# A change to a kernel

A Trainium2 kernel in raw Bass. Each change is traced through the code before it is run; then its result is given, and at the end why.

## The inputs

From the reference program:

~~~python
D_MODEL = 1024
BATCH = 1
SEQ = 256
DEPTH = 1
MOBA_HEADS = 8
MOBA_HEAD_DIM = 64
MOBA_BLOCK = 256
MOBA_TOPK = 3
MOBA_Q_CHUNK = 64
RG_WIDTH = D_MODEL
RG_BLOCKS = 16
RG_BLOCK_DIM = RG_WIDTH // RG_BLOCKS
RG_CONV = 4
RG_C = 8.0
RG_A_MIN = 0.9
RG_A_MAX = 0.999
DIFF_HEADS = 4
DIFF_HEAD_DIM = 64
DIFF_Q_BLOCK = 128
D_FF = 2816
FFN_CONV = 3
N_BRANCHES = 3
RMS_EPS = 1e-6
MOBA_WIDTH = MOBA_HEADS * MOBA_HEAD_DIM
DIFF_QK_WIDTH = DIFF_HEADS * 2 * DIFF_HEAD_DIM
DIFF_V_WIDTH = DIFF_HEADS * 2 * DIFF_HEAD_DIM
IN_WIDTHS = (MOBA_WIDTH, MOBA_WIDTH, MOBA_WIDTH, DIFF_QK_WIDTH, DIFF_QK_WIDTH, DIFF_V_WIDTH, RG_WIDTH, RG_WIDTH, N_BRANCHES * D_MODEL)
IN_COLS = sum(IN_WIDTHS)
_first_inputs = first_inputs
_narrow_inputs = first_inputs
DEPTH_2 = 2
POOL_WINDOWS = (2, 4, 8, 16)
N_POOL_GROUPS = 4
POOL_GROUP_DIM = D_MODEL // 16
POOL_WIDTH = N_POOL_GROUPS * POOL_GROUP_DIM
HEAD_DIM = 64
N_Q_HEADS = D_MODEL // 128
N_KV_HEADS = 2
GROUP = N_Q_HEADS // N_KV_HEADS
def setup_inputs(seed=0):
    out = dict(first_inputs(seed))
    for name, value in second_inputs(seed + 1).items():
        if name != "x":
            out[name + "_2"] = value
    return out
def setup_inputs(seed=0):
    import zlib
    import numpy as np
    out = dict(_drawn_inputs(seed))
    spreads = {}
    factors = {'pool_scale_2': 3.643, 'attn_sinks_2': 8.0}
    for name, (base, spread) in spreads.items():
        noise = np.random.default_rng([zlib.crc32(name.encode()), seed]).standard_normal(out[name].shape)
        drawn = base * np.exp(spread * noise) if base else spread * noise
        out[name] = jnp.asarray(drawn.astype(out[name].dtype))
    for name, factor in factors.items():
        out[name] = (out[name] * factor).astype(out[name].dtype)
    return out
~~~

## The kernel

This version passes the check below. Parts that the changes do not touch are left out, as marked.

~~~python
import math
from contextlib import ExitStack
import numpy as np
import concourse.bass as bass
from concourse import mybir
P = 128
S = 256
DM = 1024
KT = DM // P
HD = 64
FF = 2816
FT = FF // P
# ... lines 13 to 25 left out
def unit_table():
    units, start = [], {}
    def phase(name, array, tiles, parts):
        start[name] = len(units)
        for t in range(tiles):
            at = 0
            for n in parts:
                units.append((array, t, at, n))
# ... lines 34 to 45 left out
    return units, start
UNITS, START = unit_table()
# ... lines 48 to 65 left out
def constants():
# ... lines 67 to 74 left out
    for g, w in enumerate((2, 4, 8, 16)):
# ... lines 76 to 86 left out
def schedule():
# ... lines 88 to 90 left out
    b = START["win1"]
# ... lines 92 to 116 left out
    for l in range(LAYERS2):
        b = START[f"win2{l}"]
# ... lines 119 to 131 left out
    b = START["win1"]
    for i, name in enumerate(("prepare_scalars", "prepare_turns", "prepare_angles", "prepare_sines", "prepare_series",
# ... lines 134 to 140 left out
def build(nc, args, out):
# ... lines 142 to 144 left out
    with ctx:
# ... lines 146 to 169 left out
        tmp = sb("tmp", [P, 4, S])
        acc = sb("acc", [P, 2, S])
        stats = sb("stats", [P, 10])
        small = sb("small", [P, 96])
        with ExitStack() as one:
            u1 = sb("u1", [P, 72, S], stack=one)
# ... lines 176 to 179 left out
        dev = sb("dev", [P, KT, S])
# ... lines 181 to 206 left out
        square_sums, dev_sums, shift_sum = ps_misc[:, 0:2], ps_score[:, 0:2], ps_stat[:, 0:S]
# ... lines 208 to 221 left out
        squared, dve_squared, summed, rooted, inverted, spread = (
            sem(n) for n in ("squared", "dve_squared", "summed", "rooted", "inverted", "spread"))
        normed, x_hi, x_lo = sem("normed"), sem("x_hi"), sem("x_lo")
        res_new = sem("res_new")
        shift_ready, centred, dev_squared, scaled = (sem(n) for n in ("shift_ready", "centred", "dev_squared", "scaled"))
        added_q, added_d = sem("added_q"), sem("added_d")
# ... lines 228 to 234 left out
        branch_read, merged, m_hi, m_lo = sem("branch_read"), sem("merged"), sem("m_hi"), sem("m_lo")
# ... lines 236 to 243 left out
        def wait(eng, s, base, it=0, per=0):
            if isinstance(it, int):
                if base + it * per > 0:
                    eng.wait_ge(s, base + it * per)
            else:
                eng.wait_ge(s, it * per + base)
        def repeat(eng, name, count, per, body, peel_first=False):
            rounds = count // per
            lo, hi = (1 if peel_first else 0), rounds - 1
            n0 = START[name]
# ... lines 254 to 279 left out
        def tile(ten, t, it=0, per=0):
            return ten[:, t:t + 1, :] if isinstance(it, int) else ten[:, bass.ds(it * per + t, 1), :]
        def tap(cols, width, k, i, it):
            a = COLS[cols] + width * i + k
            return vec[:, a:a + 1] if isinstance(it, int) else vec[:, bass.ds(it * (6 * width) + a, 1)]
        def as_tile(ap):
            return ap.rearrange("p (o s) -> p o s", o=1)
# ... lines 287 to 301 left out
        results("wout1", KT, res_new)
        results("up1", UPT, conv_done)
        results("down1", KT, res_new)
        for l in range(LAYERS2):
            results(f"win2{l}", WIN2, copied)
            results(f"merge2{l}", MERGE2, branch_read)
            results(f"wout2{l}", KT, res_new)
            results(f"up2{l}", UPT, conv_done)
            results(f"down2{l}", KT, res_new)
        def bank_of(r):
            return unit_bank[r % 3]
        def down_bank(name, t):
            return unit_bank[(RESULT[name] + t % 2) % 3]
        def copies_before(l):
            return 7 * KT + WIN2 * l
        BRANCH_BASE = {0: 0, KT: MERGE1, 2 * KT: MERGE1 + MERGE2}
        def branch_bank(r, which, t):
            return unit_bank[r % 3][:, which * S:(which + 1) * S] if which < 2 else (ps_stat, ps_misc)[t % 2][:, S:2 * S]
        def branch_part(base, t, branch):
            if branch == 0:
                return merged_tile(base, t)
            return tmp[:, 2 * (t % 2) + branch - 1, :]
        def merged_tile(base, t):
            return u1[:, XR + t, :] if base == 0 else u2[:, 42 + t % 2, :]
        def gate_tile(l, branch, t):
            return u1[:, GATE1 + branch * KT + t, :] if l is None else u2[:, GATE2 + branch * KT + t, :]
        NORMS = ("mix", "ffn", "final", "ln10", "ln20", "ln11", "ln21")
        XIN = {n: KT * i for i, n in enumerate(NORMS)}
# ... lines 330 to 344 stand in the diff
                sp.dma_start(x[:, 2 * i:2 * i + 2, :], args["x"][:, 2 * i:2 * i + 2, :]).then_inc(load_x[i], 16)
            sp.dma_start(ident, args["const"][:, 0:P]).then_inc(load_ident, 16)
            sp.dma_start(vec[:], args["vec"]).then_inc(load_vec, 16)
            def load(n, it=0, per=0):
                array, t, first, blocks = UNITS[n]
                wait(sp, split_lo, n - RING + 1, it, per)
                tiles = per // len(DOWN_PARTS) if array.startswith("w_down") else per
                src = args[array][t:t + 1] if isinstance(it, int) else args[array][bass.ds(it * tiles + t, 1)]
                sp.dma_start(raw[:, n % RING, 0:blocks * P], src[:, :, first * P:(first + blocks) * P].rearrange(
                    "o p n -> (o p) n")).then_inc(arrived[n % RING], 16)
            def loads(name, count, per):
                repeat(sp, name, count, per, lambda n, i, it: load(n, it, per))
            for n in range(RING):
                load(n)
            sp.dma_start(const[:, P:], args["const"][:, P:]).then_inc(load_const, 16)
            sp.dma_start(ipos[:], args["positions"]).then_inc(load_pos, 16)
            sp.dma_start(rgw[:], args["rg_w"]).then_inc(load_rg, 16)
            sp.dma_start(poolw[:], args["pool_w"]).then_inc(load_rg, 16)
            for n in range(RING, WIN1 + MERGE1):
                load(n)
            loads("wout1", KT, 3)
            loads("up1", UPT, 6)
            loads("down1", DOWN, 6)
            for l in range(LAYERS2):
                for n in range(START[f"win2{l}"], START[f"merge2{l}"]):
                    load(n)
# ... lines 371 to 379 left out
        def _(pool):
# ... lines 381 to 387 left out
            def step_scores(j):
# ... lines 389 to 391 left out
                wait(pool, logits, j - 1)
                pool.tensor_scalar(table[:, j % 2, :], cst("alibi", 3 * P), 2.0 ** -slope, None, ALU.mult).then_inc(tabled, 1)
            def step_pool_sums(l):
                link(pool.memset(pads[:, :, :, 0:16], 0.0))
                pool.wait_ge(copied, copies_before(l) + 8)
                for i in range(3):
                    w = 2 ** i
                    link(pool.tensor_tensor(pads[:, i + 1, :, 2 * w - 1:16 + S], pads[:, i, :, 2 * w - 1:16 + S],
                                            pads[:, i, :, w - 1:16 + S - w], ALU.add))
                s16 = u2[64:128, 41, :]
                link(pool.tensor_tensor(s16, pads[64:128, 3, 1, 16:16 + S], pads[64:128, 3, 1, 8:8 + S], ALU.add))
                for g, (src, t) in enumerate(((pads[0:64, 1, 0, 16:16 + S], 0), (pads[64:128, 2, 0, 16:16 + S], 0),
# ... lines 404 to 407 left out
                    link(pool.tensor_tensor(dst, src, rc, ALU.mult))
                pool.tensor_tensor(u2[:, 39:41, :], u2[:, 39:41, :], pads[:, 0, :, 16:16 + S], ALU.subtract).then_inc(pooled, 1)
            def step_rg_input(t):
# ... lines 411 to 416 left out
                pool.tensor_scalar(u1[:, QA + t, :], u1[:, KC + t, :], 2.0, -1.0, ALU.mult, ALU.add).then_inc(rg_driven, 1)
# ... lines 418 to 425 left out
                        STEPS[name](*a)
            def ffn(f, name):
                def low(t, it=0):
                    wait(pool, f_hi, FT * f + t + 1, it, 3)
                    pool.tensor_tensor(tile(flo, t, it, 3), tile(fprod, t % 3), tile(fhi, t, it, 3).bitcast(f32), ALU.subtract) \
                        .then_inc(f_lo, 1)
                def body(n, i, it):
                    if i % 2 == 0:
                        return
                    p, t = FT * f + i // 2, i // 2
                    wait(pool, conv_done, KT + 2 * p + 2, it, 6)
                    wait(pool, gelued, p + 1, it, 3)
                    wait(pool, f_lo, p - 2, it, 3)
                    pool.tensor_tensor(tile(fprod, t % 3), tile(ugate, t % 3), tile(uval, t % 3), ALU.mult).then_inc(product, 1)
                    if t or not isinstance(it, int):
                        low(t - 1, it)
                repeat(pool, name, UPT, 6, body, peel_first=True)
                low(FT - 1)
            def merge(base, units):
                for t in range(KT):
                    m = merged_tile(base, t)
                    for branch in (2, 1):
                        done = units * t + (1 if units == 2 and branch == 2 else units)
                        pool.wait_ge(branch_read, BRANCH_BASE[base] + done)
                        ins = pool.tensor_tensor(m, m, branch_part(base, t, branch), ALU.add)
                        if branch == 1:
# ... lines 452 to 474 stand in the diff
                        pool.wait_ge(dev_squared, KT * (i + 1))
                    pool.tensor_tensor(dev[:, t, :], dev[:, t, :], mean_rows, ALU.add).then_inc(recentred, 1)
            for n in range(WIN1):
                steps(n)
            merge(0, 2)
            add_squares("ffn")
            ffn(0, "up1")
            add_squares("final")
            for l in range(LAYERS2):
                for n in range(START[f"win2{l}"], START[f"merge2{l}"]):
                    steps(n)
                merge(KT * (1 + l), 1)
                layer_norm(f"ln1{l}")
                ffn(1 + l, f"up2{l}")
                layer_norm(f"ln2{l}")
        @block.scalar
        def _(act):
            def hi_part(n, it=0, per=0):
                if n >= len(UNITS):
                    return
                blocks = UNITS[n][3]
                wait(act, arrived[n % RING], 16 * (n // RING + 1), it, 16 * per // RING)
                wait(act, unit_done, n - RING + 1, it, per)
                act.activation(whi[:, n % RING, 0:blocks * P], raw[:, n % RING, 0:blocks * P], ACT.Copy).then_inc(split_hi, 1)
            def norm_root(which, eps):
                if which in LNI:
                    act.wait_ge(mean_spread, LNI[which] + 1)
                    act.activation(mean_rows, spread_mean, ACT.Copy).then_inc(mean_copied, 1)
                    act.wait_ge(var_ready, LNI[which] + 1)
                    src, scale = statistic(VAR), 1.0
                else:
                    act.wait_ge(summed, SUM[which])
                    src, scale = square_sums, 1.0 / DM
                act.activation(statistic(DEVIATION), src, ACT.Sqrt, scale=scale, bias=eps_col(eps)).then_inc(rooted, 1)
# ... lines 509 to 515 left out
            def norm_affine(which, last):
                g, b = which[:3] + "_g" + which[3], which[:3] + "_b" + which[3]
                for t in range(KT):
                    act.wait_ge(scaled, KT * LNI[which] + t + 1)
                    if not last:
                        act.activation(xhi[:, t, :], dev[:, t, :], ACT.Identity, scale=col(g, t), bias=col(b, t)).then_inc(x_hi, 1)
                    act.activation(x[:, t, :], dev[:, t, :], ACT.Identity, scale=col(g, t), bias=col(b, t)).then_inc(normed, 1)
            def norm_hi(which, src):
                for t in range(KT):
                    act.wait_ge(normed, XIN[which] + t + 1)
                    act.activation(xhi[:, t, :], src[:, t, :], ACT.Copy).then_inc(x_hi, 1)
            for t in range(0, KT, 2):
                act.wait_ge(load_x[t // 2], 16)
                act.activation(dev[:, t, :], x[:, t, :], ACT.Square).then_inc(squared, 1)
# ... lines 530 to 532 left out
            norm_hi("mix", dev)
            hi_part(1)
            hi_part(2)
            def step_prepare_sines():
                act.wait_ge(angles, 1)
                act.activation(rope_cs[:, 1, :], tmp[:, 0, :], ACT.Sin).then_inc(sines, 1)
                act.activation(rope_cs[:, 0, :], tmp[:, 0, :], ACT.Sin, scale=0.5).then_inc(sines, 1)
# ... lines 540 to 550 left out
            def step_scores(j):
                act.wait_ge(logits, j + 1)
                s = j % 4
                for q, (a, b) in enumerate(((0, P), (P, 3 * P))):
# ... lines 555 to 561 left out
            def step_weights(w):
                act.wait_ge(turned, w + 1)
                wait(act, valued, w - 1)
                act.activation(probT[:, w % 2, :], ps_turn[:, 0:3 * P], ACT.Copy).then_inc(turn_read, 1)
            def step_values(w):
# ... lines 567 to 571 left out
                elif w < 12:
                    h = w - 8
                    act.activation(u1[:, KC + h, :], ps_out[:, 0:S], ACT.Square).then_inc(diff_sq, 1)
# ... lines 575 to 589 left out
            def step_rg_gates(t):
                u = MISC[("rg_gates", t)]
                act.wait_ge(misc_done, u + 1)
                wait(act, rg_in, t - 1)
                act.activation(tmp[:, t % 2, :], ps_misc[:, 0:S], ACT.Tanh, scale=0.5, bias=small[:, HBA + t:HBA + t + 1]).then_inc(rg_tanh, 1)
                act.activation(tmp[:, 2 + t % 2, :], ps_misc[:, S:2 * S], ACT.Tanh, scale=0.5, bias=small[:, HBX + t:HBX + t + 1]).then_inc(misc_read, 1)
                act.wait_ge(rg_tanh, 2 * t + 1)
                act.activation(u1[:, QA + t, :], tmp[:, t % 2, :], ACT.Tanh, scale=small[:, SP2 + t:SP2 + t + 1],
# ... lines 598 to 623 left out
            def steps(n, last):
# ... lines 625 to 627 left out
                    STEPS[name](*a)
                if n < last:
                    hi_part(n + 3)
                for name, *a in late:
                    if name in STEPS:
                        STEPS[name](*a)
            for n in range(WIN1):
                act.wait_ge(unit_done, n + 1)
                ps = bank_of(n)[:, 0:S]
                if 24 <= n < 32:
                    t = n - 24
                    act.activation(u1[:, XR + t, :], ps, ACT.Identity, scale=col("rg_conv", 5 * t + 3),
                                   bias=col("rg_conv", 5 * t + 4)).then_inc(conv_start, 1)
                elif n < 40:
                    act.activation(u1[:, n if n < 24 else RGATE + n - 32, :], ps, ACT.Copy).then_inc(copied, 1)
                else:
                    act.activation(u1[:, GATE1 + n - 40, :], ps, ACT.Tanh, scale=0.5,
                                   bias=small[:, HBG + n - 40:HBG + n - 39]).then_inc(copied, 1)
                steps(n, WIN1 - 1)
            def merge(first, per_tile, base):
                for t in range(KT + 1):
                    if t < KT:
                        for u in range(per_tile):
                            hi_part(first + per_tile * t + u + 2)
                    t -= 1
                    if t < 0:
                        continue
# ... lines 655 to 690 stand in the diff
                    act.activation(tile(fhi, t, it, 3), tile(fprod, t % 3), ACT.Copy).then_inc(f_hi, 1)
                def body(n, i, it):
                    hi_part(n + 2, it, 6)
                    p, r = FT * f + i // 2, (i // 2) % 3
                    wait(act, unit_done, n + 1, it, 6)
                    wait(act, product, p - 2, it, 3)
                    ps, dst = bank_of(RESULT[name] + i)[:, 0:S], (ugate, uval)[i % 2][:, r, :]
                    if silu:
                        act.activation(dst, ps, ACT.Copy, scale=tap(cols, 3, 2, i, it)).then_inc(conv_start, 1)
                    else:
                        act.activation(dst, ps, ACT.Identity, scale=tap(cols, 4, 2, i, it), bias=tap(cols, 4, 3, i, it)) \
                            .then_inc(conv_start, 1)
                    if i % 2:
                        wait(act, conv_done, KT + 2 * p + 1, it, 6)
                        act.activation(ugate[:, r, :], ugate[:, r, :], ACT.Silu if silu else ACT.Gelu_apprx_tanh).then_inc(gelued, 1)
                    elif i or not isinstance(it, int):
                        high(i // 2 - 1, it)
                repeat(act, name, UPT, 6, body, peel_first=True)
                high(FT - 1)
            wout(START["wout1"], "ffn")
            norm_root("ffn", RMS_EPS)
            norm_hi("ffn", dev)
            ffn(0, "up1", "ffn_1", False)
            down("down1", "final")
            norm_root("final", RMS_EPS)
            norm_hi("final", x)
            for l in range(LAYERS2):
                first = START[f"win2{l}"]
# ... lines 719 to 732 left out
                merge(START[f"merge2{l}"], 1, KT * (1 + l))
                wout(START[f"wout2{l}"], f"ln1{l}")
# ... lines 735 to 737 left out
                down(f"down2{l}", f"ln2{l}")
                norm_root(f"ln2{l}", LN_EPS)
                norm_affine(f"ln2{l}", l == LAYERS2 - 1)
        @block.tensor
        def _(pe):
            def product_of(ps, slot, block, hi, lo, first, last):
                w = slice(block * P, (block + 1) * P)
                pe.matmul(ps, whi[:, slot, w], hi, start=first, stop=False)
                pe.matmul(ps, whi[:, slot, w], lo, start=False, stop=False)
                return pe.matmul(ps, wlo[:, slot, w], hi, start=False, stop=last)
            def begin(n, result, it=0, per=0, rper=0):
                wait(pe, split_lo, n + 1, it, per)
                if result is not None and result >= 2:
                    ahead = 0 if isinstance(it, int) else rper
                    done, count = FREE[result - 2 + ahead]
                    wait(pe, done, count - ahead, it, rper)
            def plain(n, result, ps, it=0, per=0, rper=0, ready=None):
                begin(n, result, it, per, rper)
                for k in range(KT):
                    if ready is not None:
                        pe.wait_ge(ready[0], ready[1] + k + 1)
                    mm = product_of(ps, n % RING, k, xhi[:, k, :], xlo[:, k, :], k == 0, k == KT - 1)
                mm.then_inc(unit_done, 1)
            def token_sums(dst, sources):
                for h in range(2):
                    for i, (src, ready, count) in enumerate(sources):
                        if h == 0:
                            pe.wait_ge(ready, count)
                        mm = pe.matmul(dst[:, h:h + 1], src[:, h * P:(h + 1) * P], ones[:, 0:1], start=(i == 0),
                                       stop=(i == len(sources) - 1))
                return mm
            def spread_out(dst, i):
                return pe.matmul(dst, ones[:], diag[:, i, :], start=True, stop=True)
            def rms(which):
# ... lines 772 to 778 stand in the diff
            def layer_norm_shift(which):
                pe.wait_ge(res_new, RES[which] + 1)
# ... lines 781 to 789 stand in the diff
                pe.wait_ge(inverted, SUM[which])
                spread_out(spread_inverse, 1).then_inc(spread, 1)
            def step_turn_v(which, half):
                u = MISC[("turn_v", which, half)]
                pe.wait_ge(copied, 12 * (which + 1))
                wait(pe, misc_read, u)
                for t in range(4):
                    mm = pe.transpose(ps_misc[:, t * P:(t + 1) * P], u1[:, (VA, VC)[which] + t, half * P:(half + 1) * P], ident)
                mm.then_inc(misc_done, 1)
            def step_turn_v2(l):
                u = MISC[("turn_v2", l)]
                pe.wait_ge(copied, copies_before(l) + 2)
                wait(pe, misc_read, u)
                for half in range(NQT):
                    mm = pe.transpose(ps_misc[:, half * P:(half + 1) * P], u2[:, V2, half * P:(half + 1) * P], ident)
                mm.then_inc(misc_done, 1)
            def step_rope(l, i):
                u = MISC[("rope", l, i)]
                tile = K2 if i == 0 else Q2 + i - 1
                pe.wait_ge(copied, copies_before(l) + tile + 1)
                wait(pe, misc_read, u)
                pe.matmul(ps_misc[:, 0:S], swap, u2[:, tile, :], start=True, stop=True).then_inc(misc_done, 1)
            def step_scores(j):
                u, q, k, qp, kp, slope = head(j)
                if j < 16:
                    pe.wait_ge(copied, 12 if j < 8 else 24)
# ... lines 816 to 818 left out
                wait(pe, logits, j)
# ... lines 820 to 822 left out
            def step_weights(w):
                pe.wait_ge(weighted, w + 1)
                wait(pe, turn_read, w)
# ... lines 826 to 829 left out
            def step_values(w):
# ... lines 831 to 834 left out
                elif w < 12:
# ... lines 836 to 842 left out
                wait(pe, out_read, outs_before(w))
                pe.matmul(ps_out[off:off + m, 0:S], v[:, 0, c:c + m], probT[:, w % 2, 0:S], start=True, stop=False)
                pe.matmul(ps_out[off:off + m, P:S], v[:, 1, c:c + m], probT[:, w % 2, S:3 * P], start=False, stop=True).then_inc(valued, 1)
            def step_diff_stats():
                u = MISC[("diff_stats",)]
                wait(pe, misc_read, u)
# ... lines 849 to 856 left out
            def step_rg_gates(t):
# ... lines 858 to 861 left out
                wait(pe, misc_read, u)
# ... lines 863 to 866 left out
            def step_pool_mix(l):
                u = MISC[("pool_mix", l)]
                pe.wait_ge(pooled, l + 1)
                wait(pe, misc_read, u)
# ... lines 871 to 881 left out
            def merge(first, result, units, ready):
                n, r = first, result
                for t in range(KT):
                    for parts in units:
# ... lines 886 to 890 left out
                        for which, (y, blocks) in enumerate(parts):
# ... lines 892 to 897 left out
            def wout(name, base, which):
                for t in range(KT):
                    r = RESULT[name] + t
                    plain(START[name] + t, r, bank_of(r)[:, 0:S], ready=(m_lo, base) if t == 0 else None)
                    if t == 1 and which in LNI:
                        layer_norm_shift(which)
            def up(name, which):
                def body(n, i, it):
                    r = RESULT[name] + i
                    plain(n, r, bank_of(r)[:, 0:S], it, 6, 6, ready=(x_lo, XPART[which]) if i == 0 and isinstance(it, int) else None)
                repeat(pe, name, UPT, 6, body, peel_first=True)
            def down(name, f, which):
                def body(n, i, it):
# ... lines 911 to 913 left out
                    if t == 0 and isinstance(it, int):
                        pe.wait_ge(f_lo, FT * f + k0 + DOWN_PARTS[part])
                    for k in range(DOWN_PARTS[part]):
                        mm = product_of(down_bank(name, t)[:, 0:S], n % RING, k, fhi[:, k0 + k, :], flo[:, k0 + k, :],
                                        k0 + k == 0, k0 + k == FT - 1)
                    mm.then_inc(unit_done, 1)
                    if which in LNI and i == len(DOWN_PARTS) and isinstance(it, int) and it == 0:
# ... lines 921 to 929 left out
            merge(START["merge1"], RESULT["merge1"], [[(0, 4), (12, 4)], [(4, 8)]],
# ... lines 931 to 936 left out
            for l in range(LAYERS2):
                name = f"win2{l}"
                for i in range(WIN2):
                    r = RESULT[name] + i
                    plain(START[name] + i, r, bank_of(r)[:, 0:S], ready=(x_lo, XPART["ln20" if l else "final"]) if i == 0 else None)
                    steps(START[name] + i)
                merge(START[f"merge2{l}"], RESULT[f"merge2{l}"], [[(0, 2), (2, 4), (6, 2)]],
# ... lines 944 to 947 left out
                down(f"down2{l}", 1 + l, f"ln2{l}")
                layer_norm(f"ln2{l}")
        @block.vector
        def _(dve):
# ... lines 952 to 956 left out
            def lo_part(n, it=0, per=0):
# ... lines 958 to 960 left out
                wait(dve, split_hi, n + 1, it, per)
                dve.tensor_tensor(wlo[:, n % RING, w], raw[:, n % RING, w], whi[:, n % RING, w].bitcast(f32), ALU.subtract) \
                    .then_inc(split_lo, 1)
            def low(dst, src, hi, done):
                dve.tensor_tensor(dst, src, hi.bitcast(f32), ALU.subtract).then_inc(done, 1)
            def on_diagonal(i, c, done):
                for h in range(2):
                    ins = dve.tensor_scalar(diag[:, i, h * P:(h + 1) * P], ident, statistic(c + h, 1), None, ALU.mult)
                ins.then_inc(done, 1)
# ... lines 970 to 983 left out
            def deviation(which, t, it=0):
                wait(dve, shift_ready, LNI[which] + 1)
                wait(dve, res_new, RES[which] + t + 1, it, 2)
                dve.scalar_tensor_tensor(tile(dev, t, it, 2), as_tile(shift_sum), -1.0 / P, tile(x, t, it, 2), ALU.mult, ALU.add) \
                    .then_inc(centred, 1)
            def layer_norm(which, last):
                i = LNI[which]
                dve.wait_ge(dev_summed, i + 1)
                link(dve.tensor_scalar(statistic(NMEAN), dev_sums, -1.0 / DM, None, ALU.mult))
# ... lines 993 to 996 left out
                dve.scalar_tensor_tensor(statistic(VAR), square_sums, 1.0 / DM, statistic(MEAN2), ALU.mult, ALU.subtract).then_inc(var_ready, 1)
                dve.wait_ge(mean_copied, i + 1)
                link(dve.tensor_tensor(dev[:, 0, :], dev[:, 0, :], mean_rows, ALU.add))
                invert(which)
                for s in range(KT + 2):
                    if s < KT:
                        if s:
                            dve.wait_ge(recentred, (KT - 1) * i + s)
                        dve.tensor_tensor(dev[:, s, :], dev[:, s, :], spread_inverse, ALU.mult).then_inc(scaled, 1)
                    if s >= 2 and not last:
# ... lines 1007 to 1012 left out
            for t in range(1, KT, 2):
                dve.wait_ge(load_x[t // 2], 16)
                dve.tensor_tensor(dev[:, t, :], x[:, t, :], x[:, t, :], ALU.mult).then_inc(dve_squared, 1)
# ... lines 1016 to 1018 left out
            rms("mix", "norm_mix_g", dev)
# ... lines 1020 to 1022 left out
            def step_prepare_scalars():
# ... lines 1024 to 1026 left out
                for i in range(2):
                    link(dve.tensor_tensor_reduce(out=lamdot[:], in0=col(f"lq{i + 1}", 0, HD), in1=col(f"lk{i + 1}", 0, HD), scale=1.0,
                                                  scalar=0.0, op0=ALU.mult, op1=ALU.add, accum_out=small[:, LAMS + i:LAMS + i + 1]))
                link(dve.tensor_scalar(neg, col("rg_lambda", 0, KT), -1.0, None, ALU.mult))
                dve.tensor_tensor(small[:, SP2:SP2 + KT], neg, col("rg_lambda", 0, KT), ALU.max).then_inc(prep, 1)
            def step_prepare_turns():
                dve.wait_ge(load_pos, 16)
                dve.wait_ge(load_const, 16)
                link(dve.tensor_copy(tmp[:, 1, :], ipos[:]))
                link(dve.tensor_scalar(tmp[:, 0, :], tmp[:, 1, :], cst("freq", 1), None, ALU.mult))
                link(dve.tensor_scalar(tmp[:, 1, :], tmp[:, 0, :], 1.0 / (2 * math.pi), None, ALU.mult))
                link(dve.tensor_scalar(tmp[:, 1, :], tmp[:, 1, :], ROUND, None, ALU.add))
                link(dve.tensor_scalar(tmp[:, 1, :], tmp[:, 1, :], -ROUND, None, ALU.add))
            def step_prepare_angles():
                for part in TWO_PI:
                    link(dve.scalar_tensor_tensor(tmp[:, 0, :], tmp[:, 1, :], -part, tmp[:, 0, :], ALU.mult, ALU.add))
                dve.tensor_scalar(tmp[:, 0, :], tmp[:, 0, :], PI32, -PI32, ALU.min, ALU.max).then_inc(angles, 1)
            def step_prepare_series():
                dve.wait_ge(lam_exp, 2)
                y = small[:, SP2:SP2 + KT]
                link(dve.tensor_scalar(z, y, 2.0, None, ALU.add))
# ... lines 1048 to 1050 left out
                link(dve.tensor_scalar(poly, z2, 1.0 / 15, 1.0 / 13, ALU.mult, ALU.add))
                terms(11)
            def terms(*ds):
                for d in ds:
                    link(dve.tensor_tensor(poly, poly, z2, ALU.mult))
                    link(dve.tensor_scalar(poly, poly, 1.0 / d, None, ALU.add))
            def step_prepare_sum():
                terms(9, 7, 5, 3)
            def step_prepare_softplus():
# ... lines 1060 to 1062 left out
                link(dve.scalar_tensor_tensor(small[:, SP2:SP2 + KT], poly, 4.0, neg, ALU.mult, ALU.add))
                link(dve.tensor_tensor(small[:, NLAM:NLAM + 1], small[:, LAMS + 3:LAMS + 4], small[:, LAMS + 2:LAMS + 3], ALU.subtract))
                link(dve.tensor_scalar(small[:, NLAM:NLAM + 1], small[:, NLAM:NLAM + 1], -LAM_INIT, None, ALU.add))
            def step_prepare_cosines():
                dve.wait_ge(sines, 2)
                link(dve.tensor_tensor(rope_cs[:, 0, :], rope_cs[:, 0, :], rope_cs[:, 0, :], ALU.mult))
                link(dve.tensor_scalar(rope_cs[:, 0, :], rope_cs[:, 0, :], -2.0, 1.0, ALU.mult, ALU.add))
                dve.memset(small[:, 91:92], 0.0).then_inc(prep, 1)
            def step_scores(j):
# ... lines 1072 to 1082 left out
                for q, (a, b) in enumerate(((0, P), (P, 3 * P))):
                    r = dve.tensor_tensor_reduce(out=prob[:, s, a:b], in0=ps_score[:, a:b], in1=tab[:, a:b], scale=HD ** -0.5,
                                                 scalar=-3.0e38, op0=ALU.add, op1=ALU.max, accum_out=neg_max[:, q:q + 1])
# ... lines 1086 to 1090 left out
            def step_weights(w):
                js = score_heads(w)
                dve.wait_ge(expd, js[-1] + 1)
                for j in js:
                    s = j % 4
                    total = small[:, ROWSUM + 2 * s:ROWSUM + 2 * s + 2]
                    if w >= 12:
                        link(dve.tensor_tensor(total, total, small[:, SINK + 2 * s:SINK + 2 * s + 2], ALU.add))
# ... lines 1099 to 1105 left out
                for q, a, b in ranges:
                    r = dve.tensor_scalar(prob[:, s, a:b], prob[:, s, a:b], small[:, RECIP + 2 * s + q:RECIP + 2 * s + q + 1], None, ALU.mult)
                    if len(js) == 2:
                        link(r)
                        r = dve.scalar_tensor_tensor(prob[:, s, a:b], prob[:, s1, a:b], r1[:, q:q + 1], prob[:, s, a:b], ALU.mult, ALU.add)
# ... lines 1111 to 1129 left out
            def step_rg_gates(t):
                dve.wait_ge(misc_read, MISC[("rg_gates", t)] + 1)
                xr = u1[:, XR + t, :]
                dve.scalar_tensor_tensor(xr, tmp[:, 2 + t % 2, :], 1.0, xr, ALU.add, ALU.mult).then_inc(rg_in, 1)
            def step_rg_recip(t):
                dve.wait_ge(rg_tanh, 2 * t + 2)
                rec = u1[:, KC + t, :]
                link(dve.tensor_scalar(rec, u1[:, QA + t, :], 1.0, None, ALU.add))
                dve.reciprocal(rec, rec).then_inc(rg_recip, 1)
            def step_rg_scan(t):
                dve.wait_ge(rg_driven, t + 1)
                dve.tensor_tensor_scan(u1[:, VA + t, :], u1[:, QA + t, :], u1[:, XR + t, :], 0.0, ALU.mult, ALU.add).then_inc(rg_state, 1)
# ... lines 1142 to 1144 left out
            def step_rope(l, i):
                dve.wait_ge(misc_done, MISC[("rope", l, i)] + 1)
                t = u2[:, K2 if i == 0 else Q2 + i - 1, :]
                wait(dve, roped, 5 * l + i)
                dve.tensor_tensor(tmp[:, 3, :], ps_misc[:, 0:S], rope_cs[:, 1, :], ALU.mult).then_inc(misc_read, 1)
                link(dve.tensor_tensor(t, t, rope_cs[:, 0, :], ALU.mult))
                dve.wait_ge(misc_read, MISC[("rope", l, i)] + 1)
                dve.tensor_tensor(t, t, tmp[:, 3, :], ALU.add).then_inc(roped, 1)
# ... lines 1153 to 1155 left out
            def step_gated_conv(l, t):
# ... lines 1157 to 1161 left out
                link(dve.tensor_scalar(y, z[:, 2:], col(f"conv{l}", 3 * t + 2), None, ALU.mult))
                for k in (1, 0):
                    link(dve.scalar_tensor_tensor(y, z[:, k:k + S], col(f"conv{l}", 3 * t + k), y, ALU.mult, ALU.add))
                dve.tensor_tensor(y, y, u2[:, GB + t, :], ALU.mult).then_inc(gconv, 1)
                dve.wait_ge(gconv_hi, 2 * l + t + 1)
                low(ylo[:, 6 + t, :], y, yhi[:, 6 + t, :], gconv_lo)
            STEPS = {"prepare_scalars": step_prepare_scalars, "prepare_turns": step_prepare_turns,
                     "prepare_angles": step_prepare_angles, "prepare_series": step_prepare_series,
                     "prepare_sum": step_prepare_sum, "prepare_softplus": step_prepare_softplus,
                     "prepare_cosines": step_prepare_cosines, "scores": step_scores, "weights": step_weights, "values": step_values,
                     "diff_stats": step_diff_stats, "diff_norm": step_diff_norm, "rg_gates": step_rg_gates, "rg_recip": step_rg_recip, "rg_scan": step_rg_scan,
                     "rg_split": step_rg_split, "rope": step_rope, "pool_mix": step_pool_mix, "gated_conv": step_gated_conv}
            def steps(n, last):
                for name, *a in SLOTS.get(n + 1, []):
                    if name == "weights":
                        STEPS[name](*a)
                if n < last:
                    lo_part(n + 3)
                for name, *a in SLOTS.get(n, []):
                    if name in STEPS and name != "weights":
                        STEPS[name](*a)
            def merge(l, first, result, units, base):
                def split(t):
                    dve.wait_ge(m_hi, base + t + 1)
                    dve.scalar_tensor_tensor(xlo[:, t, :], merged_tile(base, t), 0.5, xhi[:, t, :].bitcast(f32), ALU.mult,
                                             ALU.subtract).then_inc(m_lo, 1)
                n, r = first, result
# ... lines 1189 to 1204 stand in the diff
                dve.scalar_tensor_tensor(tile(x, t, it, tiles), tile(x, t, it, tiles), alpha, as_tile(bank[:, 0:S]), ALU.mult, ALU.add) \
                    .then_inc(res_new, 1)
# ... lines 1207 to 1216 stand in the diff
                    q = KT + UPT * f + i
                    dst = (ugate, uval)[i % 2][:, (i // 2) % 3, :]
                    ps = bank_of(RESULT[name] + i)
                    wait(dve, conv_start, q + 1, it, 6)
                    dve.scalar_tensor_tensor(dst[:, 1:], ps[:, 0:S - 1], tap(cols, width, 1, i, it), dst[:, 1:], ALU.mult, ALU.add) \
                        .then_inc(tap1, 1)
                    wait(dve, tap1, q - KT + 1, it, 6)
                    dve.scalar_tensor_tensor(dst[:, 2:], ps[:, 0:S - 2], tap(cols, width, 0, i, it), dst[:, 2:], ALU.mult, ALU.add) \
                        .then_inc(conv_done, 1)
                repeat(dve, name, UPT, 6, body, peel_first=True)
# ... lines 1227 to 1238 stand in the diff
                    ps, xr = bank_of(n), u1[:, XR + t, :]
                    dve.wait_ge(conv_start, t + 1)
                    for back in (1, 2):
                        link(dve.scalar_tensor_tensor(xr[:, back:], ps[:, 0:S - back], col("rg_conv", 5 * t + 3 - back), xr[:, back:],
                                                      ALU.mult, ALU.add))
                    dve.scalar_tensor_tensor(xr[:, 3:], ps[:, 0:S - 3], col("rg_conv", 5 * t), xr[:, 3:], ALU.mult, ALU.add) \
                        .then_inc(conv_done, 1)
                steps(n, WIN1 - 1)
            merge(None, START["merge1"], RESULT["merge1"], [(0, 2), (1,)], 0)
            wout("wout1", "ffn", 1.0)
            rms("ffn", "norm_ffn_g", dev)
            up(0, "up1", "ffn_1", 4)
            down("down1", "final", 1.0)
            rms("final", "final_g", x)
            for l in range(LAYERS2):
                lo_part(START[f"win2{l}"] + 2)
                for n in range(START[f"win2{l}"], START[f"merge2{l}"]):
                    steps(n, START[f"merge2{l}"] - 1)
                merge(l, START[f"merge2{l}"], RESULT[f"merge2{l}"], [(0, 1, 2)], KT * (1 + l))
                wout(f"wout2{l}", f"ln1{l}", ALPHA)
                layer_norm(f"ln1{l}", False)
                up(1 + l, f"up2{l}", f"ffn_2{l}", 3)
                down(f"down2{l}", f"ln2{l}", ALPHA)
                layer_norm(f"ln2{l}", l == LAYERS2 - 1)
ROUND = 1.5 * 2.0 ** 23
def _two_pi_parts():
# ... lines 1265 to 1291 left out
def layout(g):
# ... lines 1293 to 1317 left out
    for l in range(LAYERS2):
        w_in = g["w_in_2"][l]
        u, q, k, v, xc, gb, gc, gates = np.split(w_in, np.cumsum([256, 512, 128, 128, 256, 256, 256]), 1)
# ... lines 1321 to 1336 left out
def kernel(**inputs):
# ... lines 1338 to 1341 left out
    args = {n: nc.dram_tensor(f"in_{n}", a.shape, mybir.dt.from_np(a.dtype), kind="ExternalInput").ap() for n, a in arrays.items()}
# ... lines 1343 to 1346 left out
~~~

## The check

Each version is built for the chip and then run in the instruction-level simulator with its race detector on. The run must end, and the outputs must be finite and agree with the reference within bounds. A version can fail by a data race, a semaphore race, a deadlock, NaN or inf, wrong values, a read of memory that it has not written, or a refusal by the build. The simulator fills memory that was never written with NaN and refuses most reads of bytes that still belong to an earlier tile.

## Change 1, to the kernel above

~~~diff
--- before.py
+++ after.py
@@ -330,15 +330,11 @@
         XPART = XIN
         SUM = {n: i + 1 for i, n in enumerate(NORMS)}
         SQ = {"mix": 0, "ffn": KT // 2, "final": KT // 2 + KT}
-        ACCQ = {n: (KT - 1) * i for i, n in enumerate(NORMS[1:])}
+        ACCQ = {n: (KT - 2) * i for i, n in enumerate(NORMS[1:])}
         LNI = {"ln10": 0, "ln20": 1, "ln11": 2, "ln21": 3}
         RES = {"ffn": 0, "final": KT, "ln10": 2 * KT, "ln20": 3 * KT, "ln11": 4 * KT, "ln21": 5 * KT}
-        def deviations_due(t):
-            return [] if t < 2 else [0, 1, 2] if t == 2 else [t]
-        def deviations_due_down(t, it):
-            if not isinstance(it, int):
-                return [t - 2]
-            return [] if t < 2 else [4, 5, 6] if t == KT - 2 else [7]
+        def square_place(t, it):
+            return as_tile(tmp[:, t % (4 if isinstance(it, int) else 2), :])
         @block.sync
         def _(sp):
             for i in range(KT // 2):
@@ -452,23 +448,24 @@
                             ins.then_inc(merged, 1)
                         else:
                             link(ins)
-            def add_tile(which, t, sums, src, done, base):
-                if t == 0:
-                    pool.tensor_copy(acc[:, sums, :], src).then_inc(done, 1)
-                else:
-                    pool.wait_ge(done, base + t)
-                    pool.tensor_tensor(acc[:, sums, :], acc[:, sums, :], src, ALU.add).then_inc(done, 1)
+            def add_tile(t, sums, one, other, done, base):
+                if t == 1:
+                    pool.tensor_tensor(acc[:, sums, :], other, one, ALU.add).then_inc(done, 1)
+                elif t > 1:
+                    pool.wait_ge(done, base + t - 1)
+                    pool.tensor_tensor(acc[:, sums, :], acc[:, sums, :], one, ALU.add).then_inc(done, 1)
             def add_squares(which):
                 for t in range(KT - 1):
                     pool.wait_ge(squared, SQ[which] + t + 1)
-                    add_tile(which, t, 0, dev[:, t, :], added_q, ACCQ[which])
+                    add_tile(t, 0, dev[:, t, :], dev[:, 0, :], added_q, ACCQ[which])
             def layer_norm(which):
                 i = LNI[which]
                 for t in range(KT - 1):
                     pool.wait_ge(centred, KT * i + t + 1)
-                    add_tile(which, t, 1, dev[:, t, :], added_d, (KT - 1) * i)
+                    add_tile(t, 1, dev[:, t, :], dev[:, 0, :], added_d, (KT - 2) * i)
                     pool.wait_ge(dev_squared, KT * i + t + 1)
-                    add_tile(which, t, 0, tmp[:, t % 2, :], added_q, ACCQ[which])
+                    ring = 2 if which[:3] == "ln2" and t < 4 else 4
+                    add_tile(t, 0, tmp[:, t % ring, :], tmp[:, 0, :], added_q, ACCQ[which])
                 pool.wait_ge(mean_copied, i + 1)
                 for t in range(1, KT):
                     if t == KT - 1:
@@ -655,36 +652,42 @@
                     act.wait_ge(merged, base + t + 1)
                     act.activation(xhi[:, t, :], merged_tile(base, t), ACT.Copy, scale=0.5).then_inc(m_hi, 1)
             merge(START["merge1"], 2, 0)
-            def square_deviation(which, t, it=0):
+            def square(which, t, it=0):
+                if which not in LNI:
+                    wait(act, res_new, RES[which] + t + 1, it, 2)
+                    act.activation(tile(dev, t, it, 2), tile(x, t, it, 2), ACT.Square).then_inc(squared, 1)
+                    return
                 wait(act, centred, KT * LNI[which] + t + 1, it, 2)
-                if t >= 2 or not isinstance(it, int):
+                if not isinstance(it, int):
                     wait(act, added_q, ACCQ[which] + t - 1, it, 2)
-                act.activation(as_tile(tmp[:, t % 2, :]), tile(dev, t, it, 2), ACT.Square).then_inc(dev_squared, 1)
+                elif t >= 4:
+                    act.wait_ge(added_q, ACCQ[which] + t - 2)
+                act.activation(square_place(t, it), tile(dev, t, it, 2), ACT.Square).then_inc(dev_squared, 1)
             def wout(first, which):
                 for t in range(KT):
                     hi_part(first + t + 2)
                     if t == 0:
                         load_sqrt()
                     if which in LNI:
-                        for u in deviations_due(t):
-                            square_deviation(which, u)
+                        due = [] if t < 3 else [0, 1] if t == 3 else [t - 2] if t < KT - 1 else [KT - 3, KT - 2]
                     else:
-                        act.wait_ge(res_new, RES[which] + t + 1)
-                        act.activation(dev[:, t, :], x[:, t, :], ACT.Square).then_inc(squared, 1)
+                        due = [t - 1] if t else []
+                    for u in due:
+                        square(which, u)
+                square(which, KT - 1)
             def down(name, which):
                 def body(n, i, it):
                     hi_part(n + 2, it, 6)
-                    t = i // 3
-                    if i % 3 < 2:
+                    if isinstance(it, int) and n < START[name] + 6:
                         return
-                    if which in LNI:
-                        for u in deviations_due_down(t, it):
-                            square_deviation(which, u, it)
-                    else:
-                        wait(act, res_new, RES[which] + t + 1, it, 2)
-                        act.activation(tile(dev, t, it, 2), tile(x, t, it, 2), ACT.Square).then_inc(squared, 1)
+                    last = isinstance(it, int)
+                    if i % 3 == 1:
+                        square(which, i // 3 - 2, it)
+                        if last and i // 3 == KT - 1:
+                            square(which, KT - 2)
                 load_sqrt()
                 repeat(act, name, DOWN, 6, body, peel_first=True)
+                square(which, KT - 1)
             def ffn(f, name, cols, silu):
                 def high(t, it=0):
                     wait(act, product, FT * f + t + 1, it, 3)
@@ -772,7 +775,7 @@
                 if which == "mix":
                     sources = [(dev[:, t, :], (squared, dve_squared)[t % 2], t // 2 + 1) for t in range(KT)]
                 else:
-                    sources = [(acc[:, 0, :], added_q, ACCQ[which] + KT - 1), (dev[:, KT - 1, :], squared, SQ[which] + KT)]
+                    sources = [(acc[:, 0, :], added_q, ACCQ[which] + KT - 2), (dev[:, KT - 1, :], squared, SQ[which] + KT)]
                 token_sums(square_sums, sources).then_inc(summed, 1)
                 pe.wait_ge(inverted, SUM[which])
                 spread_out(spread_inverse, 1).then_inc(spread, 1)
@@ -781,9 +784,9 @@
                 pe.matmul(shift_sum, ones[:], x[:, 0, :], start=True, stop=True).then_inc(shift_ready, 1)
             def layer_norm(which):
                 i = LNI[which]
-                token_sums(dev_sums, [(acc[:, 1, :], added_d, (KT - 1) * (i + 1)), (dev[:, KT - 1, :], centred, KT * (i + 1))]) \
+                token_sums(dev_sums, [(acc[:, 1, :], added_d, (KT - 2) * (i + 1)), (dev[:, KT - 1, :], centred, KT * (i + 1))]) \
                     .then_inc(dev_summed, 1)
-                token_sums(square_sums, [(acc[:, 0, :], added_q, ACCQ[which] + KT - 1), (tmp[:, 1, :], dev_squared, KT * (i + 1))]) \
+                token_sums(square_sums, [(acc[:, 0, :], added_q, ACCQ[which] + KT - 2), (tmp[:, 3, :], dev_squared, KT * (i + 1))]) \
                     .then_inc(summed, 1)
                 pe.wait_ge(mean_ready, i + 1)
                 spread_out(spread_mean, 0).then_inc(mean_spread, 1)
@@ -1189,16 +1192,17 @@
                 for t in range(KT):
                     for unit, branches in enumerate(units):
                         lo_part(n + 2)
-                        if unit == len(units) - 1 and t:
-                            split(t - 1)
                         dve.wait_ge(unit_done, n + 1)
                         if t >= 2:
                             dve.wait_ge(merged, base + t - 1)
+                            dve.wait_ge(m_lo, base + t - 1)
                         for which, branch in enumerate(branches):
                             ins = dve.scalar_tensor_tensor(branch_part(base, t, branch), gate_tile(l, branch, t), 1.0,
                                                            branch_bank(r, which, t), ALU.add, ALU.mult)
                         ins.then_inc(branch_read, 1)
                         n, r = n + 1, r + 1
+                    if t:
+                        split(t - 1)
                 split(KT - 1)
             def residual(name, t, n, alpha, bank, it=0, per=0, tiles=0):
                 wait(dve, unit_done, n + 1, it, per)
@@ -1207,10 +1211,12 @@
             def wout(name, which, alpha):
                 for t in range(KT):
                     lo_part(START[name] + t + 2)
+                    if which in LNI and t >= 2:
+                        for u in [0, 1] if t == 2 else [t - 1]:
+                            deviation(which, u)
                     residual(name, t, START[name] + t, alpha, bank_of(RESULT[name] + t))
-                    if which in LNI:
-                        for u in deviations_due(t):
-                            deviation(which, u)
+                if which in LNI:
+                    deviation(which, KT - 1)
             def up(f, name, cols, width):
                 def body(n, i, it):
                     lo_part(n + 2, it, 6)
@@ -1227,12 +1233,16 @@
             def down(name, which, alpha):
                 def body(n, i, it):
                     lo_part(n + 2, it, 6)
+                    t = i // 3
+                    if which in LNI and i % 3 == 0 and not (isinstance(it, int) and t < 2):
+                        deviation(which, t - 2, it)
                     if i % 3 == 2:
-                        residual(name, i // 3, n, alpha, down_bank(name, i // 3), it, 6, 2)
-                        if which in LNI:
-                            for u in deviations_due_down(i // 3, it):
-                                deviation(which, u, it)
+                        if which in LNI and t == KT - 1:
+                            deviation(which, KT - 2)
+                        residual(name, t, n, alpha, down_bank(name, t), it, 6, 2)
                 repeat(dve, name, DOWN, 6, body, peel_first=True)
+                if which in LNI:
+                    deviation(which, KT - 1)
             for n in range(WIN1):
                 if 24 <= n < 32:
                     t = n - 24
~~~

### Trace

1. The diff in order.
 - Helpers: `ACCQ` goes from 7 to 6 per norm; `deviations_due*` are removed; `square_place` picks `tmp[:, t % 4]` for integer `it`, else `t % 2`.
 - Pool: `add_tile` drops the copy and begins at t=1 with `other + one`; `tmp` is read in a ring of 2 or 4.
 - Scalar: `square` replaces `square_deviation`; squares are moved in `wout` and `down`.
 - PE: counts become `KT - 2`; the last square is read from `tmp[:, 3]`.
 - Vector: in `merge`, `split(t - 1)` moves behind the branch products and a wait on `m_lo` is added; in `wout` and `down`, deviations run before the residual, the last one afterwards.

2. Count of `added_q` and `added_d`. `add_tile` runs for t=0..6; t=0 issues nothing, t=1..6 increment once each, so 6 per norm. `ACCQ` = 6·i for ffn, final, ln10, ln20, ln11, ln21 in execution order. At t=2 the wait is base+1, met by t=1; at t=6 it is base+5. PE waits `ACCQ + 6` and `6 * (i + 1)`. All agree.

3. Could t=1 overwrite `acc` while PE still reads the previous norm's sum? PE's read gives `summed`, which leads through the root, `inverted`, `spread` and the next up or win phase to the conv or copy semaphores Pool meets before the next norm. At t=1 Pool has waited `squared >= SQ + 2`, or `centred` and `dev_squared` at 8i+2, so both operands exist. It is `tensor_tensor` on SBUF only, legal on Pool. Closed.

4. `wout` with a layer norm, Vector. t=2: `deviation` 0 and 1, then residual 2; t=3: deviation 2, residual 3; t=7: deviation 6, residual 7; then deviation 7. Each waits `res_new >= RES + u + 1`, already produced by an earlier residual on the same queue. `shift_ready` comes from PE after unit t=1 and needs only `res_new >= RES + 1`, produced at t=0. Tiles 0..7 once each.

5. `wout`, Scalar. t=3: squares 0, 1; t=4: 2; t=5: 3; t=6: 4; t=7: 5, 6; afterwards 7. At t=3 `hi_part(first + 5)` precedes square 0. Vector's t=2 needs the split of first+4, made by Scalar at t=2, so `centred` 2 arrives. Vector's t=3 (deviation 2) needs `split_hi` of first+5, issued before Scalar's squares at t=3. No circle.

6. Ring of four in `wout`. Tile 4 goes to `tmp` 0, read by add 1; the wait is `ACCQ + 2`, add 2 finished. Tile 5 goes to 1 (read by add 1), wait +3. Tile 6 to 2 (read by add 2), wait +4. Tile 7 to 3 (read by add 3), wait +5. Pool reads `tmp[:, t % 4]` up to t=6 in slot 2; PE reads slot 3 after `dev_squared` 8(i+1). Add 5 needs square 5 only, so square 7's wait does not circle.

7. Do slots 2 and 3, new for squares, still belong to anyone? `branch_part` uses all four in `merge`, read by Pool. Squares wait `centred`, which follows `res_new` and `unit_done` of wout, which follows `m_lo`, `m_hi` and `merged` for all tiles. `step_rope` writes `tmp[:, 3]` only in the next layer's win phase, after Vector's `layer_norm`, which follows `dev_summed` and PE's square sums through `summed`. Ordered both ways.

8. `down` in rounds. `repeat` is partly left out; `per=6`, `tile(..., it, 2)` and the removed schedule (loop `[t - 2]`, then `[4, 5, 6]`, `[7]`) show 24 units: round 0 peeled, rounds 1 and 2 in the loop with i=0..5, the last unrolled with i=18..23. Vector: loop i=0, 3 gives tiles 2it-2 and 2it-1, so 0, 1 then 2, 3. Last: i=18 gives 4, i=21 gives 5, i=23 gives 6 before residual 7, then 7. Each residual precedes its deviation.

9. Scalar in `down`: round 0 returns after `hi_part`. Loop i=1, 4 gives t=-2, -1, tiles 0..3. Last: i=19 gives 4; i=22 gives 5 and 6; after `repeat`, 7. For it=1, t=-2: `centred` wait 8·LNI - 1 + 2 = 8·LNI + 1, right for tile 0. For the rms norms `res_new` is RES - 1 + 2 = RES + 1, right. `bass.ds(it * 2 - 2, 1)` starts at 0, within bounds.

10. Slots in `down`. Loop slots: -2 % 2 = 0, -1 % 2 = 1. Tile 2 into slot 0 waits ACCQ - 3 + 4 = ACCQ + 1, which is add 1, the one that reads both 0 and 1. Tile 3 waits ACCQ + 2. Pool uses ring 2 for t<4 when the name begins `ln2`: tiles 2, 3 read from 0, 1. Then tile 4 into slot 0 waits ACCQ + 2 (add 2 read it), tile 5 into slot 1 waits ACCQ + 3 (add 3 read it), tiles 6 and 7 use 2 and 3. Pool at t=4, 5, 6 reads 0, 1, 2. Match.

11. `merge`, Vector, two units per tile. At t=1 both units' products, then `split(0)` waiting `m_hi` base+1. Scalar's pass t=1 issues `hi_part(first + 4)` and `(first + 5)` before `m_hi` 0; the latter needs only units through first+2, whose split lows Vector issued earlier (`lo_part(first + 3)` at t=0). `merged` 0 needs branch reads of t=0. No circle; one unit per tile is shorter still.

12. Could branch 0 overwrite a layer tile `u2[:, 42 + t % 2]` still being read? At t=2 the slot held tile 0: `merged` base+1 covers Pool, and the new `m_lo >= base + 1` is `split(0)`, issued at the end of t=1 after `m_hi` 0. At t=7: `m_lo` base+6 is `split(5)`, issued at t=6. `split(6)` follows at t=7, `split(7)` after. The wait is always met by earlier work on that queue.

13. Recentring of `dev` against late squares: Pool waited `dev_squared` for t up to 6 and waits 8(i+1) at t=7; Vector's change to `dev[:, 0]` follows `var_ready`'s inputs, which need all squares. The rms norms' `dev` is rewritten only behind `inverted`, after Pool's adds and PE's sums.

14. The riskiest access is the change of square ring inside `down` for ln2: tiles 4 and 5 land in slots last read as tiles 2 and 3. `act.wait_ge(added_q, ACCQ[which] + t - 2)` covers exactly those reads. Counts, slots and waits are consistent everywhere printed, so the version is expected to pass; the residue is the hidden body of `repeat`.

Verdict before the run: it passes the check (chance of passing: 90 in 100).

### Result

The version deadlocked.

~~~text
DeadlockException: Deadlock detected!
simulate(): machine quiescent with 41 timeline(s) still parked — deadlock:
  core 0 I-10708: parked on SemWait { wait: SyncWait { sync_type: semaphore, id: 148, ant_name: Some("added_d"), wait_mode: sem_ge_imm, wait_value: Some(12), wait_reg: None }, receive_overhead_ns: 29 }
  core 0 I-15263: parked on SemWait { wait: SyncWait { sync_type: semaphore, id: 112, ant_name: Some("split_hi"), wait_mode: sem_ge_imm, wait_value: Some(280), wait_reg: None }, receive_overhead_ns: 7 }
  core 0 I-1530: parked on SemWait { wait: SyncWait { sync_type: semaphore, id: 144, ant_name: Some("centred"), wait_mode: sem_ge_imm, wait_value: Some(15), wait_reg: None }, receive_overhead_ns: 8 }
[cut]
~~~

## Trying a fix

`added_d >= 12` is PE's wait in `layer_norm` for `ln20`, 6 * 2. `centred >= 15` is 8 + 6 + 1, deviation 6 of `ln20`, awaited by Scalar's square 6 and Pool's add 6. `split_hi >= 280` is Vector's `lo_part` of unit 279, likely `down20`'s unit 23 plus 2. The rest is cut. The added `square(which, KT - 2)` runs in Scalar's body i=22. Vector issues deviation 6 in body i=23, behind `lo_part(n + 2)`, whose `hi_part` Scalar issues only in its own i=23: a circle. The rms squares wait `res_new` of residual 6, from i=20, and escape it. In `wout` square and deviation share pass t=7, behind that pass's `hi_part`. Square 6 must follow the `hi_part` of i=23; moving it there keeps Vector's new order and every count.

~~~diff
--- before.py
+++ after.py
@@ -684,6 +684,6 @@
                     if i % 3 == 1:
                         square(which, i // 3 - 2, it)
-                        if last and i // 3 == KT - 1:
-                            square(which, KT - 2)
+                    elif last and i == 3 * KT - 1:
+                        square(which, KT - 2)
                 load_sqrt()
                 repeat(act, name, DOWN, 6, body, peel_first=True)
~~~

Scalar now issues the split of unit n + 2 in i=23 before it waits for `centred` 15, so Vector passes `lo_part` and reaches deviation 6. Square 6 still precedes square 7, and slots and counts stay as they were. The `hi_part` of i=23 depends on unit completions, not on squares. `ln21` gets the same change. The remaining risk is a race in slot reuse, or a fault after `ln20` that the stop hid; both look small. Chance of passing: 90 in 100.

The patched version passed the check.

The pass confirms that Scalar's square 6 standing before the `hi_part` of i=23 closed the circle; it proves nothing for a chip, where the patched version was not run. The patch cures the fault: one square moves one trip later, and no wait is added or lost. The split of `down` into 24 units and the first unit of `down20` rest on left-out lines, marked likely only for the unit number. `ln21` shares the mended body, and `wout` needs no mending.

## Why change 1 failed

The rule comes from the code: each engine's queue is in order, so a wait may depend only on work whose own prerequisites do not stand behind that wait.

Before the change, `deviations_due_down` gave both engines the list `[4, 5, 6]` in the same trip, t = `KT - 2`, and each ran it behind its own `hi_part` or `lo_part`. The Trainium skill's "Debugging Trainium Hangs" names unsatisfiable semaphore waits as a cause of hangs, so a chip would hang too (not run).

The trace in hindsight. Steps 8 and 9 hold both halves of the cycle and never join them. Step 8 places deviation 6 at "i=23 gives 6 before residual 7"; step 9 gives squares 5 and 6 to i=22. Step 8 checked only that each residual precedes its deviation and left out `lo_part(n + 2, it, 6)`, the first call in that same body.

Step 5 did test this interplay of `hi_part`, `lo_part` and squares, but only in `wout`, where it holds. Step 10 checked slots in `down`, not circular waits.

Writing the i=22 and i=23 bodies of both engines side by side would have shown the circle. Step 14 is false where it says "Counts, slots and waits are consistent everywhere printed" and where it leaves only `repeat` as residue. The square ring that it ranks as riskiest stands unaltered in the patched version, which passed; the printed bodies decide the case.

To carry over. When a change moves a semaphore wait, or the work that meets it, on engines that also feed each other, list every wait in front of that work and see that none of them needs something queued behind the first wait. In a loop, do this for each kind of trip, the last one included.
